# A change to a kernel

A Trainium2 kernel in Tile. Each change is traced through the code before it is run; then its result is given, and at the end why.

## The inputs

From the reference program:

~~~python
D_MODEL = 1024
BATCH = 1
SEQ = 256
DEPTH = 1
HEAD_DIM = 64
SB_HEADS = 8
MB_HEADS = 8
SB_WIDTH = SB_HEADS * HEAD_DIM
MB_WIDTH = MB_HEADS * HEAD_DIM
SB_QBLOCK = 128
MB_BLOCK = 256
MB_TOPK = 3
MB_QCHUNK = 64
REL_BUCKETS = 32
REL_MAX_DIST = 128
IN_WIDTH = 3 * SB_WIDTH + 3 * MB_WIDTH + 2 * D_MODEL
N_EXPERTS = 64
N_GROUPS = 8
TOPK_GROUPS = 4
TOPK_EXPERTS = 8
EXPERT_FF = 256
SHARED_FF = 256
ROUTED_SCALE = 2.5
MOE_ROW_BLOCK = 256
N_MOD = 6
EPS = 1e-6
NEG = -1e30
D_CONV = D_MODEL
CONV_WIDTH = 3
MLA_HEADS = 8
QK_NOPE = 128
QK_ROPE = 64
V_HEAD = 128
Q_LORA = 256
KV_LORA = 128
ROPE_THETA = 10000.0
Q_BLOCK = 128
MEM_LEN = 256
MEM_HEADS = 4
MEM_HEAD_DIM = D_MODEL // MEM_HEADS
N_EXPERTS_2 = 16
EXPERT_FF_2 = 1024
CAPACITY_FACTOR = 2
IN_COLS = 3 * D_CONV + Q_LORA + KV_LORA + QK_ROPE + 2 * D_MODEL
_drawn_inputs = setup_inputs
def setup_inputs(seed=0):
    out = dict(first_inputs(seed))
    for name, value in second_inputs(seed + 1).items():
        if name != "x":
            out[name + "_2"] = value
    return out
def setup_inputs(seed=0):
    import zlib
    import numpy as np
    out = dict(_drawn_inputs(seed))
    spreads = {}
    factors = {'norm_mix_g_2': 2.917,
     'conv_b_2': 4.249,
     'q_norm_g_2': 8.0,
     'kv_norm_g_2': 8.0,
     'b_gate_2': 8.0,
     'norm_mem_g_2': 8.0,
     'norm_memkv_g_2': 8.0,
     'norm_moe_g_2': 10.209,
     'norm_final_g_2': 8.031}
    for name, (base, spread) in spreads.items():
        noise = np.random.default_rng([zlib.crc32(name.encode()), seed]).standard_normal(out[name].shape)
        drawn = base * np.exp(spread * noise) if base else spread * noise
        out[name] = __import__('jax').numpy.asarray(drawn.astype(out[name].dtype))
    for name, factor in factors.items():
        out[name] = (out[name] * factor).astype(out[name].dtype)
    return out
~~~

## The kernel

This version passes the check below. Parts that the changes do not touch are left out, as marked.

~~~python
import math
from collections import deque
from contextlib import ExitStack, nullcontext
import numpy as np
import concourse.bass as bass
import concourse.tile as tile
from concourse import mybir
from concourse.masks import make_identity
F32 = mybir.dt.float32
F32R = mybir.dt.float32r
BF16 = mybir.dt.bfloat16
I32 = mybir.dt.int32
AF = mybir.ActivationFunctionType
ALU = mybir.AluOpType
AX = mybir.AxisListType.X
PSUM = bass.MemoryType.PSUM
DRAM = bass.MemoryType.DRAM
P = 128
T = 256
D = 1024
KD = D // P
# ... lines 22 to 38 stand in the diff
            out.append(g)
    return out
GROUP_PAIRS = _group_pairs()
TAP = None
def tap(nc, name, ap):
    if TAP is not None and name in TAP:
        nc.sync.dma_start(TAP[name], ap)
def body(tc, I, out):
    nc = tc.nc
    ctx = ExitStack()
    const = ctx.enter_context(tc.tile_pool(name="const", bufs=1))
    dram = ctx.enter_context(tc.tile_pool(name="dram", bufs=1, space=DRAM))
# ... lines 51 to 54 left out
    def bank(tag="d"):
        return banks["pool"].tile([P, 512], F32, name="ps_" + tag, tag=tag, bufs=banks["bufs"][tag])
    def big(slot, shape, dt, name):
        return const.tile(shape, dt, name=name, tag=f"m{slot}")
# ... lines 59 to 65 left out
    lanes = deque()
    def ring_tile():
        w = big(lanes[0], [P, 2048], F32, "w")
        lanes.rotate(-1)
        return w
    def add_lanes(*ids):
        lanes.extend(ids)
    def drop_lanes(*ids):
        for i in ids:
            lanes.remove(i)
    def load(src):
        w = ring_tile()
        w = w[:, :src.shape[-1]]
        nc.sync.dma_start(w, src)
        return w
    def cload(name, shape, dt=F32, eng=None):
        t = const.tile(shape, dt, name="c_" + name)
        (eng or nc.scalar).dma_start(t, I[name])
        return t
    vec = cload("vec", list(I["vec"].shape), eng=nc.sync)
    xT = big(0, [P, KD, T], F32, "xT")
    def col(name, n):
        o = VEC[name]
        return vec[:, o:o + n]
    ident = const.tile([P, P], F32, name="ident")
    make_identity(nc, ident)
# ... lines 92 to 96 left out
    nc.vector.tensor_add(ident2, ident[:, :64], ident[:, 64:])
    ident32 = const.tile([P, 32], F32, name="ident32")
    nc.vector.tensor_add(ident32, ident2[:, :32], ident2[:, 32:])
    iota = col("iota", P)
    iotac = col("iotac", 1)
    slotc = lambda n: col("iotac" if n == 1 else f"slot{n}", 1)
    own = lambda n: col(f"own{n}", 2 * n)
    before = const.tile([P, T], BF16, name="before")
    nc.gpsimd.memset(before, 1.0)
    nc.gpsimd.affine_select(out=before, in_=before, pattern=[[1, T]], base=0, channel_multiplier=-1,
                            compare_op=ALU.is_gt, fill=0.0)
    after = const.tile([64, 64], F32, name="after")
    nc.gpsimd.memset(after, 1.0)
    nc.gpsimd.affine_select(out=after, in_=after, pattern=[[-1, 64]], base=0, channel_multiplier=1,
                            compare_op=ALU.is_gt, fill=0.0)
# ... lines 112 to 114 left out
    def squares(pool, acc, src, ks, scale=None, eng=None):
        for k in ks:
            sq = acc if k == 0 else pool.tile([P, T], F32, name="sq", tag="t1", bufs=5)
            last = nc.scalar.activation(sq, src[:, k], AF.Square, scale=1.0 if scale is None else scale[:, k:k + 1])
            if k:
                (eng or nc.gpsimd).tensor_add(acc, acc, sq)
        return last
    def token_sums(acc):
        ps = bank("t")
# ... lines 124 to 126 left out
    def rsqrt_of(pool, ms, width, after=None):
# ... lines 128 to 138 left out
        nc.scalar.activation(y, y, AF.Exp, scale=-0.5)
# ... lines 140 to 146 left out
        ps = bank(tag)
# ... lines 148 to 151 left out
    def order(late, early):
        tc.add_manual_dep(late.ins, early.ins.name,
# ... lines 154 to 167 left out
    def split(src, hi, lo, eng=nc.vector):
# ... lines 169 to 195 left out
        def chunk(self, w, nk, ncols, eng=nc.vector):
# ... lines 197 to 226 left out
    mem_k = big(1, [P, KD, T], F32, "mem_k")
# ... lines 228 to 237 left out
    def ada(ps, u, first, last, pair):
        for half in range(2):
            w = load(I["w_ada"][2 * pair + half]).rearrange("p (k n) -> p k n", k=4)
            for j in range(4):
                mm = nc.tensor.matmul(ps[32 * j:32 * j + 32], scz[:, 4 * half + j, 31 - u:63 - u], w[:, j],
# ... lines 243 to 254 left out
    hm = big(2, [P, KD, T], F32, "hm")
# ... lines 256 to 270 left out
    rmc = const.tile([P, 2], F32, name="rmc")
# ... lines 272 to 296 left out
    for i in range(4):
        mm = ada(ps_a, i, i == 0, i == 3, i)
# ... lines 299 to 305 left out
    bias = big(11, [P, 8, 256], F32, "bias")
    for i in range(4):
        ps = bank("t")
# ... lines 309 to 323 left out
    caprow = const.tile([1, 64], F32, name="caprow")
    nc.gpsimd.dma_start(caprow, I["caprow"])
    qk = {}
    for nm, slot in (("sb", 3), ("mb", 4)):
# ... lines 328 to 375 left out
    def scores(lhs, rhs, n, i0, l0, nl, r0, nr, stop=True):
# ... lines 377 to 383 left out
    def softplus(ps, nq, name):
# ... lines 385 to 387 left out
        nc.scalar.activation(t, t, AF.Exp, scale=-1.0)
        nc.scalar.activation(t, t, AF.Ln, bias=1.0)
        sp = (keep() if nq == P else spl()).rearrange("p (h q) -> p h q", q=nq)
        nc.vector.scalar_tensor_tensor(sp.rearrange("p h q -> p (h q)"), f, 0.0, t, op0=ALU.max, op1=ALU.add)
        nc.gpsimd.affine_select(out=sp, in_=sp, pattern=[[0, 512 // nq], [1, nq]], base=0, channel_multiplier=-1,
                                compare_op=ALU.is_gt, fill=0.0)
        return sp
    def stick(ps, nq):
        a = (keep() if nq == P else aTs()).rearrange("p (h q) -> p h q", q=nq)
        nc.scalar.activation(a, ps, AF.Exp)
        nc.gpsimd.affine_select(out=a, in_=a, pattern=[[0, 512 // nq], [1, nq]], base=0, channel_multiplier=-1,
                                compare_op=ALU.is_gt, fill=0.0)
        return a
    def av(nm, v, j, a0, a1):
        ps = bank("t").rearrange("p (a t) -> p a t", a=2)
# ... lines 403 to 429 left out
    def mb_p(n, i0, qb):
        nk = P * (qb + 1)
        pss = scores(qk["q_mb"], qk["k_mb"], n, i0, qb * P, P, 0, nk)
        ps_ = []
        for r in range(2):
            s = pa.tile([P, n, nk], F32, name="mb_s", tag="t512", bufs=3)
            nc.vector.tensor_add(s, pss[r], bias[:, 2 * i0 + r:2 * (i0 + n - 1) + r + 1:2, T - nk:])
            m = pa.tile([P, n], F32, name="mb_m", tag="mbm", bufs=4)
            nc.vector.reduce_max(m, s, axis=AX)
            nc.vector.tensor_scalar(m, m, -1.0, 0.0, op0=ALU.mult, op1=ALU.add)
            l = pa.tile([P, n], F32, name="mb_l", tag="mbl", bufs=4)
            for i in range(n):
                nc.scalar.activation(s[:, i], s[:, i], AF.Exp, bias=m[:, i:i + 1], accum_out=l[:, i:i + 1])
            nc.vector.reciprocal(l, l)
            p = (keep() if nk == P else spl()).rearrange("p (h q) -> p h q", h=n)
            for i in range(n):
                nc.gpsimd.tensor_scalar(p[:, i], s[:, i], l[:, i:i + 1], 0.0, op0=ALU.mult, op1=ALU.add)
            ps_.append(p)
# ... lines 448 to 450 left out
    for j in range(2):
        p1 = mb_p(2, 2 * j, 1)
        a0 = []
        for r in range(2):
            ps = bank("t").rearrange("p (h q) -> p h q", h=2)
            for i in range(2):
                nc.tensor.transpose(ps[:, i, :P], p0[r][:, 2 * j + i], ident)
                nc.tensor.transpose(ps[:, i, P:], p1[r][:, i, :P], ident)
            a = aTs().rearrange("p (h q) -> p h q", h=2)
            nc.vector.tensor_copy(a, ps)
            a0.append(a)
        ps = bank("t").rearrange("p (h q) -> p h q", h=4)
        for r in range(2):
            for i in range(2):
                nc.tensor.transpose(ps[:, 2 * r + i], p1[r][:, i, P:], ident)
# ... lines 466 to 472 stand in the diff
        g_chunk(sg_sb[:, 2 * c:2 * c + 2], c, raw=True)
        more_ada()
    nc.scalar.activation(sg_sb, sg_sb, AF.Sigmoid)
    ada_cols(ps_a2, 4, 8)
    A2 = const.tile([P, KD], F32, name="A2")
    nc.vector.scalar_tensor_tensor(A2, mod[:, 4], 1.0, col("norm2_g", KD), op0=ALU.add, op1=ALU.mult)
    B2 = mod[:, 3]
    ps = bank("t")
# ... lines 481 to 494 left out
    for c in range(2):
        gts = []
        for u in range(2):
            gts.append(gmb().rearrange("p (a t) -> p a t", a=2))
# ... lines 499 to 505 left out
    b2row = big(6, [P, D], F32, "b2row")
    for q in range(2):
        ps = bank("t")
        for k in range(4):
            nc.tensor.matmul(ps[:, k * P:(k + 1) * P], B2[:, 4 * q + k:4 * q + k + 1].to_broadcast([P, P]), ident,
                             start=True, stop=True)
        nc.vector.tensor_copy(b2row[:, q * 512:(q + 1) * 512], ps)
    hx = big(7, [P, KD, T + 1], F32, "hx")
    nc.vector.tensor_copy(hx[:, :, T], B2)
    h2 = hx[:, :, :T]
    acc = pa.tile([P, T], F32, name="acc", tag="acc", bufs=2)
    ps_lg = bank("s")
    for c in range(4):
        def ev_x(j, ps):
            for a in range(2):
                k = 2 * c + a
                nc.vector.scalar_tensor_tensor(xT[:, k], ps[:, a], mod[:, 2, k:k + 1], xT[:, k],
                                               op0=ALU.mult, op1=ALU.add)
        SP.feat(I["w_out"][c], m_hi, m_lo, 256, KD, ev_x)
        squares(pa, acc, xT, (2 * c, 2 * c + 1), eng=nc.vector if c == 3 else nc.gpsimd)
        for k in (2 * c, 2 * c + 1):
            r = 64 * (k % 2)
            nc.tensor.matmul(ps_lg[r:r + 64, :T], wra[:, k], xT[:, k], start=(k < 2), stop=(k >= KD - 2),
# ... lines 529 to 538 stand in the diff
    lgT = pa.tile([P, T], F32, name="lgT")
    nc.vector.tensor_copy(lgT, ps_lg[:, :T])
    ps = bank("t").rearrange("p (b e) -> p b e", b=2)
    score = const.tile([P, 2, 64], F32, name="score")
    for b in range(2):
        nc.tensor.matmul(ps[:, b, :64], lgT[:, b * P:(b + 1) * P], ident2, start=True, stop=True)
        nc.vector.scalar_tensor_tensor(score[:, b], ps[:, b, :64], r2[:, b:b + 1], b0, op0=ALU.mult, op1=ALU.add)
    r2row = rows(const.tile([P, T], F32, name="r2row"), r2)
    b1.close()
    b2 = ExitStack()
    open_banks(b2, "b2", d=1, t=2, g=1, u=1, y=2, c=1)
# ... lines 550 to 562 stand in the diff
    for b in range(2):
        for q in range(2):
            s = slice(q * 512, (q + 1) * 512)
            t = pe.tile([P, 512], F32, name="htt", tag="yy")
            nc.scalar.activation(t, raws[2 * b + q], AF.Copy, scale=r2c[:, b:b + 1])
# ... lines 568 to 589 left out
    nc.vector.tensor_scalar(gn, gm, 1.0, -NEG, op0=ALU.subtract, op1=ALU.mult)
# ... lines 591 to 603 left out
    nc.vector.tensor_copy(selb, sel)
    cc = pm.tile([64, 1], F32, name="cc")
    ps = bank("t").rearrange("p (u e) -> p u e", u=2)
    for b in range(2):
# ... lines 608 to 616 stand in the diff
    nc.vector.tensor_scalar(same, crow, cc, 0.0, op0=ALU.is_equal, op1=ALU.add)
    nc.vector.tensor_mul(same, same, after)
    nc.vector.tensor_add(gtr, gtr, same)
    pos = pm.tile([64, 1], F32, name="pos")
    nc.vector.reduce_sum(pos, gtr, axis=AX)
    perm = pm.tile([64, 64], F32, name="perm")
    nc.vector.tensor_scalar(perm, iota[:64, :64], pos, 0.0, op0=ALU.is_equal, op1=ALU.add)
    permb = pm.tile([64, 64], BF16, name="permb")
    nc.vector.tensor_copy(permb, perm)
    ec = pm.tile([64, 2, 32], F32, name="ec")
    nc.vector.tensor_copy(ec[:, 0], iotac[:64].to_broadcast([64, 32]))
    nc.vector.tensor_copy(ec[:, 1], cc.to_broadcast([64, 32]))
    ps = bank("t").rearrange("p (u n) -> p u n", u=2)
    for u in range(2):
        idx_pe = nc.tensor.matmul(ps[:32, u, :64], ec[:, u], perm, start=True, stop=True)
# ... lines 632 to 637 left out
    ws = pm.tile([P, 2], F32, name="ws")
    nc.vector.reduce_sum(ws, wt, axis=AX)
    nc.vector.reciprocal(ws, ws)
    for b in range(2):
        nc.vector.tensor_scalar(wt[:, b], wt[:, b], ws[:, b:b + 1], 2.5, op0=ALU.mult, op1=ALU.mult)
    ps = bank("t")
    nc.tensor.matmul(ps[:64, :T], selb[:, 0], before, start=True, stop=False)
    nc.tensor.matmul(ps[:64, P:T], selb[:, 1], before[:, :P], start=False, stop=True)
    ps2 = bank("t").rearrange("p (u t) -> p u t", u=2)
# ... lines 647 to 652 stand in the diff
    rkT = pm.tile([64, T], F32, name="rkT")
    nc.vector.scalar_tensor_tensor(rkT, ps[:64, :T], 1.0, selT, op0=ALU.add, op1=ALU.mult)
    nc.vector.tensor_scalar(rkT, rkT, 1.0, 0.0, op0=ALU.subtract, op1=ALU.add)
    rkTb = pm.tile([64, T], BF16, name="rkTb")
    nc.vector.tensor_copy(rkTb, rkT)
    over = pm.tile([1, 64], F32, name="over")
    nc.vector.tensor_tensor(over, cso, caprow, op=ALU.is_gt)
    flag = pm.tile([1, 1], F32, name="flag")
    nc.vector.reduce_max(flag, over, axis=AX)
    flagi = pm.tile([1, 1], I32, name="flagi")
    nc.vector.tensor_copy(flagi, flag)
# ... lines 664 to 732 stand in the diff
        src = tensor[bass.ds(reg, 1)] if half is None else tensor[bass.ds(reg, 1), half]
        issued.append(nc.sync.dma_start(w, src.rearrange("e p n -> p (e n)")).ins)
# ... lines 735 to 741 stand in the diff
            cap = P // n
            for b in range(2):
                g_dve[:] = [nc.vector.tensor_tensor(
                    G[:, b, g].rearrange("p (e s) -> p e s", e=n),
                    iota[:, None, :cap].to_broadcast([P, n, cap]),
                    rkS[:, b, i0:i0 + n, None].to_broadcast([P, n, cap]), op=ALU.is_equal)]
        return G
    def expert_pair(groups, G):
        xg = big(xgs[0], [P, KD, 2 * P], F32, "xg")
        xgs.rotate(1)
# ... lines 752 to 759 left out
            nc.scalar.copy(xg[:, 2 * q:2 * q + 2], ps)
        for g, (i0, n) in enumerate(groups):
            expert_group(i0, n, G[:, :, g], xg[:, :, g * P:(g + 1) * P])
    def expert_group(i0, n, G, xg):
# ... lines 764 to 770 stand in the diff
        ps = bank("t")
        for j in range(n):
            c = permb[:, i0 + j:i0 + j + 1]
            nc.tensor.matmul(ps[cap * j:cap * (j + 1), :T],
# ... lines 775 to 777 left out
        nc.vector.tensor_scalar(S, ps[:, :T], slotc(n), 0.0, op0=ALU.is_equal, op1=ALU.add)
        ps = bank("t")
        for b in range(2):
            nc.tensor.matmul(ps[:, :2 * n], G[:, b], wS[:, b, i0:i0 + n].rearrange("p e u -> p (e u)"),
                             start=(b == 0), stop=(b == 1))
        wsl = pe.tile([P, 1], F32, name="wsl", tag="wsl")
        if n > 1:
            wm = pe.tile([P, 2 * n], F32, name="wm", tag="wm")
            nc.vector.tensor_mul(wm, ps[:, :2 * n], own(n))
            nc.vector.reduce_sum(wsl, wm, axis=AX)
        else:
# ... lines 789 to 803 stand in the diff
        nc.vector.scalar_tensor_tensor(act, pg[:, 256:], wsl, sl, op0=ALU.mult, op1=ALU.mult)
        pt = bank("t")
        for f in range(2):
# ... lines 807 to 813 stand in the diff
        for h in range(2):
            py = bank("y")
            for f in range(2):
                for j in range(n):
                    nc.tensor.matmul(py[cap * j:cap * (j + 1)], aT[:, f, cap * j:cap * (j + 1)],
                                     wd[j][:, f, h * 512:(h + 1) * 512], start=(f == 0), stop=(f == 1), **tp(j))
            split(py, yh[:, h * 512:(h + 1) * 512], yl[:, h * 512:(h + 1) * 512])
        for q in range(KD // 2):
# ... lines 822 to 826 left out
            if i0 == GROUP_PAIRS[0][0][0]:
                nc.vector.tensor_copy(y1[:, 2 * q:2 * q + 2], ps)
            else:
                nc.vector.tensor_add(y1[:, 2 * q:2 * q + 2], ps, y1[:, 2 * q:2 * q + 2])
    G = slots(GROUP_PAIRS[0])
# ... lines 832 to 859 stand in the diff
        h2 = big(xgs[0], [P, KD, T], F32, "h2")
        for k in range(KD):
            nc.vector.scalar_tensor_tensor(h2[:, k], xT[:, k], A2[:, k:k + 1], r2row, op0=ALU.mult, op1=ALU.mult)
            nc.scalar.activation(h2[:, k], h2[:, k], AF.Identity, bias=B2[:, k:k + 1])
        with tc.For_i(0, 64, 1) as e:
            wc = pe.tile([P, 2], F32, name="wc", tag="wsl2")
            nc.sync.dma_start(wc, wov_d[bass.ds(e, 1)].rearrange("e (b p) -> p (e b)", p=P))
            ws = [eload(I["w_gu"], e, half).rearrange("p (k n) -> p k n", k=4) for half in range(2)]
            wd = eload(I["w_down_e"], e, None).rearrange("p (f n) -> p f n", f=2)
            aT = pe.tile([P, 2, T], F32, name="aTf", tag="yy")
            for b in range(2):
                pg = bank("u")
                for k in range(KD):
                    nc.tensor.matmul(pg, h2[:, k, b * P:(b + 1) * P], ws[k // 4][:, k % 4],
                                     start=(k == 0), stop=(k == KD - 1))
                sl = pe.tile([P, 256], F32, name="slf", tag="sl")
                nc.scalar.activation(sl, pg[:, :256], AF.Silu)
                act = pe.tile([P, 256], F32, name="actf", tag="act")
                nc.vector.scalar_tensor_tensor(act, pg[:, 256:], wc[:, b:b + 1], sl, op0=ALU.mult, op1=ALU.mult)
                pt = bank("t").rearrange("p (f s) -> p f s", f=2)
                for f in range(2):
                    nc.tensor.transpose(pt[:, f, :P], act[:, f * P:(f + 1) * P], ident)
                nc.vector.tensor_copy(aT[:, :, b * P:(b + 1) * P], pt[:, :, :P])
            for q in range(KD // 2):
                ps = bank("c").rearrange("p (a t) -> p a t", a=2)
                for a in range(2):
                    k = 2 * q + a
                    for f in range(2):
                        nc.tensor.matmul(ps[:, a], wd[:, f, k * P:(k + 1) * P], aT[:, f], start=(f == 0),
                                         stop=(f == 1))
                nc.vector.tensor_add(y1[:, 2 * q:2 * q + 2], ps, y1[:, 2 * q:2 * q + 2])
    del issued[:]
    for gp in GROUP_PAIRS[FB:]:
        expert_pair(gp, slots(gp))
    tap(nc, "y1", y1)
# ... lines 895 to 901 stand in the diff
    nc.gpsimd.dma_start(cos2, I["cos"])
    sin2 = pb.tile([P, T], F32, name="sin2")
    nc.gpsimd.dma_start(sin2, I["sin"])
    fg = col("final_g", KD)
    fgm = pb.tile([P, KD], F32, name="fgm")
    nc.vector.tensor_mul(fgm, fg, col("norm_mix_g", KD))
    h_hi = big(8, [P, KD, T], F32R, "h_hi")
    h_lo = big(9, [P, KD, T], F32R, "h_lo")
    def scaled_split(k, g):
        nc.scalar.activation(h_hi[:, k], xT[:, k], AF.Copy, scale=g[:, k:k + 1])
        nc.vector.scalar_tensor_tensor(h_lo[:, k], xT[:, k], g[:, k:k + 1], h_hi.bitcast(F32)[:, k],
                                       op0=ALU.mult, op1=ALU.subtract)
    for k in range(KD):
        nc.vector.scalar_tensor_tensor(xT[:, k], y1[:, k], mod[:, 5, k:k + 1], xT[:, k], op0=ALU.mult, op1=ALU.add)
        scaled_split(k, fgm)
    acc, acc2 = [pb.tile([P, T], F32, name="acc", tag="acc", bufs=2) for _ in range(2)]
    squares(pb, acc, xT, range(KD))
    last = squares(pb, acc2, xT, range(KD), scale=fg, eng=nc.vector)
    r1 = rsqrt_of(pb, token_sums(acc), D, last)
    m2 = pb.tile([P, 2], F32, name="m2")
    nc.vector.tensor_mul(m2, r1, r1)
    nc.vector.tensor_mul(m2, m2, token_sums(acc2))
    r12 = rsqrt_of(pb, m2, D)
# ... lines 925 to 953 left out
    def conv():
        for c in range(4):
# ... lines 956 to 959 left out
            def ev_v(j, ps):
# ... lines 961 to 963 left out
                for a in range(2):
                    k = 2 * c + a
                    cw = lambda u: col("conv_w", 24)[:, 8 * u + k:8 * u + k + 1]
                    y = yc[:, a]
                    nc.scalar.activation(y, vp[:, a, 1:T + 1], AF.Identity, scale=cw(1),
                                         bias=col("conv_b", KD)[:, k:k + 1])
                    nc.vector.scalar_tensor_tensor(y, vp[:, a, 0:T], cw(0), y, op0=ALU.mult, op1=ALU.add)
                    nc.vector.scalar_tensor_tensor(y, vp[:, a, 2:T + 2], cw(2), y, op0=ALU.mult, op1=ALU.add)
# ... lines 972 to 977 left out
            yield
            SP.feat(I["w_in2"][8 + c], h_hi, h_lo, 256, KD, ev_v)
            yield
            SP.feat(I["w_in2"][4 + c], h_hi, h_lo, 256, KD, ev_gb)
            yield
    cv = conv()
    for _ in range(2):
        next(cv)
    def low_norm(src, g, nk, width, into):
        r = rstd_of(pb, src, nk, width)
        for k in range(nk):
            hk = pb.tile([P, T], F32, name="hk", tag="t1", bufs=5)
            nc.vector.scalar_tensor_tensor(hk, src[:, k], g[:, k:k + 1], r, op0=ALU.mult, op1=ALU.mult)
# ... lines 991 to 993 left out
    cq_hi, cq_lo = low_norm(cq, col("q_norm_g", 2), 2, 256, (low[:, 0:2], low[:, 2:4]))
    ck_hi, ck_lo = low_norm(ckv, col("kv_norm_g", 1), 1, 128, (low[:, 4:5], low[:, 5:6]))
    next(cv)
# ... lines 997 to 999 left out
    v_ml = big(13, [P, 2, D], F32, "v_ml")
# ... lines 1001 to 1003 left out
    wk = load(I["w_ukv"])
# ... lines 1005 to 1010 left out
    def softmax(pool, ps, scale):
        m = pool.tile([P, 2], F32, name="sm_m", tag="smm", bufs=4)
        nc.vector.reduce_max(m, ps, axis=AX)
        nc.vector.tensor_scalar(m, m, -scale, 0.0, op0=ALU.mult, op1=ALU.add)
        l = pool.tile([P, 2], F32, name="sm_l", tag="sml", bufs=4)
        p = tsm().rearrange("p (b n) -> p b n", b=2)
        for b in range(2):
            nc.scalar.activation(p[:, b], ps[:, b], AF.Exp, bias=m[:, b:b + 1], scale=scale,
                                 accum_out=l[:, b:b + 1])
        nc.vector.reciprocal(l, l)
        for b in range(2):
            nc.gpsimd.tensor_scalar(p[:, b], p[:, b], l[:, b:b + 1], 0.0, op0=ALU.mult, op1=ALU.add)
        return p
    def flipped(p):
        pt = bank("t").rearrange("p (c q) -> p c q", c=2)
        for c in range(2):
            for b in range(2):
                nc.tensor.transpose(pt[:, c, b * P:(b + 1) * P], p[:, b, c * P:(c + 1) * P], ident)
# ... lines 1029 to 1031 left out
    for h in range(8):
        ps = bank("s").rearrange("p (b n) -> p b n", b=2)
# ... lines 1034 to 1038 left out
        next(cv, None)
# ... lines 1040 to 1044 left out
    for _ in cv:
        pass
    r1r = rows(pb.tile([P, T], F32, name="r1r"), r1)
    for k in range(KD):
        nc.vector.scalar_tensor_tensor(xT[:, k], xT[:, k], fg[:, k:k + 1], r1r, op0=ALU.mult, op1=ALU.mult)
    tap(nc, "xmid", xT)
# ... lines 1051 to 1056 stand in the diff
        def ev_sg(dst, c0):
            def f(j, ps):
                nc.vector.tensor_mul(dst, ps, rb)
                for a in range(2):
                    nc.scalar.activation(dst[:, a], dst[:, a], AF.Sigmoid,
                                         bias=col("b_gate", 16)[:, c0 + a:c0 + a + 1])
# ... lines 1063 to 1073 left out
    add_lanes(7, 20)
# ... lines 1075 to 1077 left out
    for c in range(4):
        def ev(j, ps):
            nc.vector.tensor_add(xT[:, 2 * c:2 * c + 2], ps, xT[:, 2 * c:2 * c + 2])
            for k in (2 * c, 2 * c + 1):
                scaled_split(k, col("norm_mem_g", KD))
# ... lines 1083 to 1085 left out
    add_lanes(11, 12)
    rm = rsqrt_of(pb, token_sums(acc), D, last)
# ... lines 1088 to 1091 left out
    def mem_scores(h):
        ps = bank("s").rearrange("p (b n) -> p b n", b=2)
        for b in range(2):
            for u in range(2):
                nc.tensor.matmul(ps[:, b], qm[:, 2 * h + u, b * P:(b + 1) * P], mem_k[:, 2 * h + u],
                                 start=(u == 0), stop=(u == 1))
        return softmax(pb, ps, 1.0 / 16.0)
    def mem_out(h, p):
        a = flipped(p)
        po = bank("t").rearrange("p (u q) -> p u q", u=2)
        for u in range(2):
            for c in range(2):
                nc.tensor.matmul(po[:, u], mem_v[:, c, (2 * h + u) * P:(2 * h + u + 1) * P], a[:, c],
# ... lines 1105 to 1123 left out
    for c in range(4):
# ... lines 1125 to 1127 left out
        squares(pb, acc, xT, (2 * c, 2 * c + 1), eng=nc.vector if c == 3 else nc.gpsimd)
        for k in (2 * c, 2 * c + 1):
            nc.scalar.activation(h3[:, k], xT[:, k], AF.Copy, scale=col("norm_moe_g", KD)[:, k:k + 1])
# ... lines 1131 to 1135 left out
    nc.vector.tensor_copy(r3, rsqrt_of(pb, token_sums(acc), D))
# ... lines 1137 to 1140 left out
    ps = bank("t").rearrange("p (b e) -> p b e", b=2)
# ... lines 1142 to 1148 left out
    pm = b4.enter_context(tc.tile_pool(name="pm2", bufs=1))
# ... lines 1150 to 1152 left out
    nc.vector.reduce_max(mx, lg2, axis=AX)
# ... lines 1154 to 1161 left out
    ps = bank("t")
# ... lines 1163 to 1185 left out
    ps = bank("t").rearrange("p (b e) -> p b e", b=2)
# ... lines 1187 to 1190 left out
    G = big(15, [P, 2, E2, C2E], F32R, "G2")
# ... lines 1192 to 1198 left out
    ps = bank("t").rearrange("p (q n) -> p q n", q=4)
# ... lines 1200 to 1207 left out
    nc.vector.reduce_sum(wqs, wq, axis=AX)
    ps = bank("t").rearrange("p (e q) -> p e q", e=4)
# ... lines 1210 to 1229 left out
        ps = bank("g")
# ... lines 1231 to 1237 left out
        ps = bank("t")
# ... lines 1239 to 1259 left out
        py = bank("y")
# ... lines 1261 to 1284 left out
    r = rstd_of(pm, xT, KD, D, table=True, fast=True)
    of = big(10, [P, KD, T], F32, "of")
    for k in range(KD):
        nc.vector.scalar_tensor_tensor(of[:, k], xT[:, k], col("norm_final_g", KD)[:, k:k + 1], r,
                                       op0=ALU.mult, op1=ALU.mult)
# ... lines 1290 to 1297 left out
def _chunks(w, nk, ncols, pmajor):
    n = w.shape[1]
    w = w.reshape(P, nk, n) if pmajor else w.reshape(nk, P, n).transpose(1, 0, 2)
    return np.ascontiguousarray(
        w.reshape(P, nk, n // ncols, ncols).transpose(2, 0, 1, 3).reshape(n // ncols, P, nk * ncols))
def _t5_tables():
    dist = 255 - np.arange(384)
    n = np.maximum(dist, 0)
    nf = np.maximum(n, 1).astype(np.float32)
    large = 16 + (np.log(nf / np.float32(16)) / np.float32(math.log(8.0)) * np.float32(16)).astype(np.int32)
    b = np.where(n < 16, n, np.minimum(large, 31))
    oneh = (b[None, :] == np.arange(32)[:, None]) & (dist >= 0)[None, :]
    mask = np.where(dist >= 0, 0.0, NEG).astype(np.float32)
    return oneh.astype(np.float32), np.ascontiguousarray(np.broadcast_to(mask, (8, 384)))
def _rope_tables():
    inv = 1.0 / (np.float32(10000.0) ** (np.arange(0, 64, 2, dtype=np.float32) / np.float32(64)))
    ang = inv.astype(np.float32)[:, None] * np.arange(T, dtype=np.float32)[None]
    c, s = np.cos(ang), np.sin(ang)
    return (np.ascontiguousarray(np.concatenate([c, c, c, c]).astype(np.float32)),
            np.ascontiguousarray(np.concatenate([-s, s, -s, s]).astype(np.float32)))
def layout(inp):
    g = {k: np.asarray(v) for k, v in inp.items()}
    o = {}
    o["xT"] = np.ascontiguousarray(g["x"][0].T).reshape(P, KD, T)
    cols = []
    def addv(name, a):
        VEC[name] = sum(c.shape[1] for c in cols)
        cols.append(a)
    addv("c", g["c"][0].reshape(P, KD))
    addv("b_ada", g["b_ada"][0].reshape(6, P, KD).transpose(1, 0, 2).reshape(P, 48))
    for nm in ("norm1_g", "norm2_g"):
        addv(nm, g[nm][0].reshape(P, KD))
    addv("final_g", g["final_g"].reshape(P, KD))
    for nm in ("norm_mix_g", "norm_mem_g", "norm_memkv_g", "norm_moe_g"):
        addv(nm, g[nm + "_2"][0].reshape(P, KD))
    addv("norm_final_g", g["norm_final_g_2"].reshape(P, KD))
    addv("q_norm_g", g["q_norm_g_2"][0].reshape(2, P).T)
    addv("kv_norm_g", g["kv_norm_g_2"][0].reshape(1, P).T)
    addv("conv_w", g["conv_w_2"][0].reshape(24, P).T)
    addv("conv_b", g["conv_b_2"][0].reshape(KD, P).T)
    addv("b_gate", g["b_gate_2"][0].reshape(16, P).T)
    o["memT"] = np.ascontiguousarray(g["mem_2"][0].T).reshape(P, KD, T)
    w2 = g["w_in_2"][0]
    w2 = np.concatenate([w2[:, :3520], w2[:, 3456:3520], w2[:, 3520:]], axis=1)
# ... lines 1342 to 1349 left out
    o["w_ukv"] = np.ascontiguousarray(ukv.transpose(0, 2, 1, 3)).reshape(P, 2048)
    o["cos"], o["sin"] = _rope_tables()
    o["w_mem_q"] = _chunks(g["w_mem_q_2"][0], KD, 256, True)
    o["w_mem_kv"] = _chunks(g["w_mem_kv_2"][0], KD, 256, True)
    o["w_mem_out"] = _chunks(_perm_out(g["w_mem_out_2"][0]), KD, 256, False)
    o["w_router2"] = np.ascontiguousarray(g["w_router_2"][0].reshape(P, KD, 16))
    gu = np.stack([g["w_exp_gate_2"][0].reshape(16, P, KD, 4, 256), g["w_exp_up_2"][0].reshape(16, P, KD, 4, 256)],
                  axis=4)
    o["w_gu2"] = np.ascontiguousarray(gu.transpose(0, 2, 1, 3, 4, 5)).reshape(16, KD, P, 2048)
    o["w_down2"] = np.ascontiguousarray(
        _perm_out(g["w_exp_down_2"][0]).reshape(16, 4, 2, P, D).transpose(0, 1, 3, 2, 4)).reshape(16, 4, P, 2 * D)
    pidx = np.arange(P)
    addv("iotac", pidx[:, None].astype(np.float32))
    for n in (2, 4):
        cap = P // n
# ... lines 1365 to 1372 stand in the diff
    o["w_gu"] = np.ascontiguousarray(
        gu.reshape(N_EXP, P, 2, 4, 512).transpose(0, 2, 1, 3, 4)).reshape(N_EXP, 2, P, 2048)
    o["w_down_e"] = np.ascontiguousarray(
        _perm_out(g["w_down_e"][0]).reshape(N_EXP, 2, P, D).transpose(0, 2, 1, 3)).reshape(N_EXP, P, 2 * D)
# ... lines 1377 to 1382 stand in the diff
    o["w_ada"] = np.ascontiguousarray(wa).reshape(24, P, 2048)
    o["w_in"] = _chunks(g["w_in"][0], KD, 256, True)
    o["w_branch_sb"] = _chunks(g["w_branch_sb"][0], 4, 512, False)
    o["w_branch_mb"] = _chunks(g["w_branch_mb"][0], 4, 512, False)
    o["w_out"] = _chunks(_perm_out(g["w_out"][0]), KD, 256, False)
    oneh, dmask = _t5_tables()
    o["t5"] = np.zeros((32, 776), np.float32)
# ... lines 1390 to 1393 left out
def kernel(**inputs):
    import concourse.bacc as bacc
    from concourse.bass_utils import run_bass_kernel_spmd
    nc = bacc.Bacc("TRN2", target_bir_lowering=False, num_devices=1)
    arrays = {k: np.ascontiguousarray(v) for k, v in layout(inputs).items()}
# ... lines 1399 to 1405 left out
    return np.ascontiguousarray(y.reshape(D, T).T)[None]
~~~

## The check

Each version is built for the chip and then run in the instruction-level simulator with its race detector on. The run must end, and the outputs must be finite and agree with the reference within bounds. A version can fail by a data race, a semaphore race, a deadlock, NaN or inf, wrong values, a read of memory that it has not written, or a refusal by the build. The simulator fills memory that was never written with NaN and refuses most reads of bytes that still belong to an earlier tile. Tile gives a tile its slot at its first write; tiles of one tag take their slots in the order in which the code first writes them, while other ready work may be reordered; a deadlock over slots is found when the kernel is built.

## Change 1, to the kernel above

~~~diff
--- before.py
+++ after.py
@@ -22,17 +22,18 @@
 EPS = 1e-6
 NEG = -1e30
 FB = 9
+FILL = {1: (0,), 2: (1, 0), 4: (2,)}
 N_EXP = 64
-N1, N2 = 4, 36
+NF, N1, N2 = 2, 4, 34
 CAP1, CAP2, CAP4 = 128, 64, 32
 def _group_pairs():
-    s = [(i, 1) for i in range(N1)]
-    p = [(N1 + 2 * i, 2) for i in range(N2 // 2)]
-    q = [(N1 + N2 + 4 * i, 4) for i in range((N_EXP - N1 - N2) // 4)]
+    s = [(NF + i, 1) for i in range(N1)]
+    p = [(0, NF)] + [(NF + N1 + 2 * i, 2) for i in range(N2 // 2)]
+    q = [(NF + N1 + N2 + 4 * i, 4) for i in range((N_EXP - NF - N1 - N2) // 4)]
     out = []
     while s or p or q:
         g = []
-        for lst in (p, p) if len(out) < 4 or (len(p) > 2 and len(out) % 2) or not q else (q, s if s else p):
+        for lst in (p, p) if len(out) < 4 or not q or (len(out) % 2 and len(p) - 2 >= len(q) - len(s)) else (q, s or p):
             if lst:
                 g.append(lst.pop(0))
         if g:
@@ -466,7 +467,9 @@
         a1 = aTs().rearrange("p (h q) -> p h q", h=4)
         nc.vector.tensor_copy(a1, ps)
         av("mb", v_mb, j, a0, [a1[:, 2 * r:2 * r + 2] for r in range(2)])
-    add_lanes(10, 12, 13)
+    mem_kd = dram.tile([P, KD, T], F32, name="mem_kd")
+    nc.sync.dma_start(mem_kd, mem_k)
+    add_lanes(10, 12, 13, 1)
     gmb = quarters(11, "gmb")
     sg_sb = big(7, [P, KD, T], F32, "sg_sb")
     for c in range(4):
@@ -529,10 +532,21 @@
                              tile_position=(0, r))
             nc.scalar.activation(h2[:, k], xT[:, k], AF.Copy, scale=A2[:, k:k + 1])
     tap(nc, "x1", xT)
-    drop_lanes(10, 12, 13)
-    wv = [big(10 + c, [P, 2048], F32, "wv") for c in range(4)]
-    for c in range(4):
-        nc.sync.dma_start(wv[c], I["w_mem_kv"][4 + c])
+    drop_lanes(10)
+    wide = deque((10, 11, 16))
+    extra = deque([I["w_mem_kv"][4 + c] for c in range(4)] + [I["w_up_sh"], I["w_down_sh"]])
+    parked = deque()
+    def park(eng=nc.gpsimd):
+        if extra:
+            w = big(wide[0], [P, 2048], F32, "wx")
+            wide.rotate(-1)
+            eng.dma_start(w, extra.popleft())
+            parked.append(w)
+    for _ in range(2):
+        park(nc.sync)
+    shg = load(I["w_gate_sh"])
+    fixed = [load(I["w_gu"][e, u]) for u in range(2) for e in range(NF)] + [load(I["w_down_e"][e]) for e in range(NF)]
+    park(nc.sync)
     r2 = rsqrt_of(pa, token_sums(acc), D, sig_last[0])
     r2c = const.tile([P, 2], F32, name="r2c")
     nc.gpsimd.tensor_copy(r2c, r2)
@@ -550,13 +564,78 @@
     pm = b2.enter_context(tc.tile_pool(name="pm", bufs=1))
     pe = b2.enter_context(tc.tile_pool(name="pe", bufs=2))
     y1 = big(6, [P, KD, T], F32, "y1")
+    sgl = pm.tile([P, 2, T], F32, name="sgl")
+    sgb = pm.tile([P, 2, 2], F32, name="sgb")
+    def shared(ps, w, a):
+        w = w.rearrange("p (k n) -> p k n", k=KD)
+        for k in range(KD):
+            nc.tensor.matmul(ps[:, :T + 1], w[:, k, a * P:(a + 1) * P], hx[:, k], start=(k == 0), stop=(k == KD - 1))
+            yield
+    def shared_act(u, a, ps):
+        b = sgb[:, u, a:a + 1]
+        nc.vector.tensor_copy(b, ps[:, T:T + 1])
+        t = pe.tile([P, T], F32, name="sgt", tag="act")
+        nc.vector.tensor_mul(t, ps[:, :T], r2row)
+        if u == 0:
+            nc.scalar.activation(sgl[:, a], t, AF.Silu, bias=b)
+        else:
+            nc.vector.scalar_tensor_tensor(sgl[:, a], t, b, sgl[:, a], op0=ALU.add, op1=ALU.mult)
+    mem_v = None
+    def values():
+        nonlocal mem_v
+        mem_v = big(5, [P, 2, D], F32, "mem_v")
+        for c in range(4):
+            w = parked.popleft().rearrange("p (k n) -> p k n", k=KD)
+            for b in range(2):
+                ps = bank("d")
+                for k in range(KD):
+                    nc.tensor.matmul(ps[:, :256], hm[:, k, b * P:(b + 1) * P], w[:, k], start=(k == 0),
+                                     stop=(k == KD - 1))
+                    if k < KD - 1:
+                        yield
+                nc.scalar.activation(mem_v[:, b, 256 * c:256 * c + 256], ps[:, :256], AF.Copy, scale=rmc[:, b:b + 1])
+                if b == 0:
+                    yield
+            yield park
+    def shared_down():
+        w = parked.popleft().rearrange("p (f n) -> p f n", f=2)
+        for j in range(4):
+            ps = bank("d").rearrange("p (a t) -> p a t", a=2)
+            for a in range(2):
+                o = (2 * j + a) * P
+                for f in range(2):
+                    nc.tensor.matmul(ps[:, a], w[:, f, o:o + P], sgl[:, f], start=(f == 0), stop=(f == 1))
+                    yield
+            nc.vector.tensor_add(y1[:, 2 * j:2 * j + 2], ps, y1[:, 2 * j:2 * j + 2])
+    def pieces():
+        for a in range(2):
+            yield from shared(gate[a], shg, a)
+        yield from values()
+        add_lanes(2, 10)
+        w = parked.popleft()
+        for a in range(2):
+            ps = bank("d")
+            yield from shared(ps, w, a)
+            shared_act(1, a, ps)
+        add_lanes(11, 7)
+        yield from shared_down()
+        add_lanes(16)
+    gate = [bank("y") for _ in range(2)]
+    todo = pieces()
+    def fill(after, n=1):
+        for _ in range(n):
+            with tc.issue_after(after.ins):
+                then = next(todo, None)
+            if then:
+                then()
     raws = []
     for b in range(2):
         for q in range(2):
             ps = bank("cdug"[2 * b + q])
             for k in range(4):
-                nc.tensor.transpose(ps[:, k * P:(k + 1) * P], h2[:, 4 * q + k, b * P:(b + 1) * P], ident)
+                raw_pe = nc.tensor.transpose(ps[:, k * P:(k + 1) * P], h2[:, 4 * q + k, b * P:(b + 1) * P], ident)
             raws.append(ps)
+    fill(raw_pe, 5)
     score_act = nc.scalar.activation(score, score, AF.Sigmoid)
     ht_hi = big(8, [P, 2, D], F32R, "ht_hi")
     ht_lo = big(9, [P, 2, D], F32R, "ht_lo")
@@ -608,9 +687,10 @@
         nc.tensor.matmul(ps[:64, 0, :64], onesb[:, :64], selb[:, b], start=(b == 0), stop=(b == 1))
     for b in range(2):
         count_pe = nc.tensor.matmul(ps[:64, 1, :1], selb[:, b], onesb[:, :1], start=(b == 0), stop=(b == 1))
-    nc.vector.tensor_copy(cc, ps[:64, 1, :1])
+    fill(count_pe, 5)
+    nc.vector.tensor_add(cc, ps[:64, 1, :1], col("first_c", 1)[:64])
     crow = pm.tile([64, 64], F32, name="crow")
-    nc.vector.tensor_copy(crow, ps[:64, 0, :64])
+    nc.vector.tensor_add(crow, ps[:64, 0, :64], col("first_r", 64)[:64])
     gtr = pm.tile([64, 64], F32, name="gtr")
     nc.vector.tensor_scalar(gtr, crow, cc, 0.0, op0=ALU.is_gt, op1=ALU.add)
     same = pm.tile([64, 64], F32, name="same")
@@ -647,6 +727,7 @@
     for b in range(2):
         nc.tensor.transpose(ps2[:64, 0, b * P:(b + 1) * P], sel[:, b], ident)
         rank_pe = nc.tensor.transpose(ps2[:64, 1, b * P:(b + 1) * P], wt[:, b], ident)
+    fill(rank_pe, 4)
     sw = pm.tile([64, 2, T], F32, name="sw")
     nc.vector.tensor_copy(sw, ps2[:64])
     selT, wT = sw[:, 0], sw[:, 1]
@@ -664,69 +745,24 @@
     ps = bank("t").rearrange("p (u b n) -> p u b n", u=2, b=2)
     for b in range(2):
         nc.tensor.matmul(ps[:, 0, b, :64], rkT[:, b * P:(b + 1) * P], perm, start=True, stop=True)
-        nc.tensor.matmul(ps[:, 1, b, :64], wT[:, b * P:(b + 1) * P], perm, start=True, stop=True)
+        last_pe = nc.tensor.matmul(ps[:, 1, b, :64], wT[:, b * P:(b + 1) * P], perm, start=True, stop=True)
+    fill(last_pe, 6)
     rkS = pm.tile([P, 2, 64], F32, name="rkS")
     nc.vector.tensor_copy(rkS, ps[:, 0, :, :64])
     wS = pm.tile([P, 2, 64, 2], F32R, name="wS")
     nc.scalar.copy(wS[:, :, :, 0], ps[:, 1, :, :64])
     nc.vector.tensor_sub(wS[:, :, :, 1], ps[:, 1, :, :64], wS.bitcast(F32)[:, :, :, 0])
     capc = pm.tile([64, 1], F32, name="capc")
-    lt = pm.tile([64, 2], F32, name="lt")
-    nc.vector.tensor_scalar(lt[:, 0:1], pos, float(N1), float(CAP1 - CAP2), op0=ALU.is_lt, op1=ALU.mult)
-    nc.vector.tensor_scalar(lt[:, 1:2], pos, float(N1 + N2), float(CAP2 - CAP4), op0=ALU.is_lt, op1=ALU.mult)
-    nc.vector.tensor_add(capc, lt[:, 0:1], lt[:, 1:2])
+    lt = pm.tile([64, 3], F32, name="lt")
+    nc.vector.tensor_scalar(lt[:, 0:1], pos, float(NF + N1), float(CAP1 - CAP2), op0=ALU.is_lt, op1=ALU.mult)
+    nc.vector.tensor_scalar(lt[:, 1:2], pos, float(NF + N1 + N2), float(CAP2 - CAP4), op0=ALU.is_lt, op1=ALU.mult)
+    nc.vector.tensor_scalar(lt[:, 2:3], pos, float(NF), float(CAP2 - CAP1), op0=ALU.is_lt, op1=ALU.mult)
+    nc.vector.reduce_sum(capc, lt, axis=AX)
     nc.vector.tensor_scalar(capc, capc, float(CAP4), 0.0, op0=ALU.add, op1=ALU.add)
     wov = pm.tile([64, T], F32, name="wov")
     nc.vector.scalar_tensor_tensor(wov, rkT, capc, wT, op0=ALU.is_ge, op1=ALU.mult)
     wov_d = dram.tile([64, T], F32, name="wov_d")
     nc.gpsimd.dma_start(wov_d, wov)
-    sgl = pm.tile([P, 2, T], F32, name="sgl")
-    sgb = pm.tile([P, 2, 2], F32, name="sgb")
-    def shared(ps, u, a):
-        w = shw[u].rearrange("p (k n) -> p k n", k=KD)
-        for k in range(KD):
-            nc.tensor.matmul(ps[:, :T + 1], w[:, k, a * P:(a + 1) * P], hx[:, k], start=(k == 0), stop=(k == KD - 1))
-            yield
-    def shared_act(u, a, ps):
-        b = sgb[:, u, a:a + 1]
-        nc.vector.tensor_copy(b, ps[:, T:T + 1])
-        t = pe.tile([P, T], F32, name="sgt", tag="act")
-        nc.vector.tensor_mul(t, ps[:, :T], r2row)
-        if u == 0:
-            nc.scalar.activation(sgl[:, a], t, AF.Silu, bias=b)
-        else:
-            nc.vector.scalar_tensor_tensor(sgl[:, a], t, b, sgl[:, a], op0=ALU.add, op1=ALU.mult)
-    shw = [load(I["w_gate_sh"])]
-    gate = [bank("y") for _ in range(2)]
-    list(shared(gate[0], 0, 0))
-    with tc.issue_after(rank_pe.ins):
-        list(shared(gate[1], 0, 1))
-    mem_v = None
-    def values():
-        nonlocal mem_v
-        mem_v = big(5, [P, 2, D], F32, "mem_v")
-        for c in range(4):
-            w = wv[c].rearrange("p (k n) -> p k n", k=KD)
-            for b in range(2):
-                ps = bank("d")
-                for k in range(KD):
-                    nc.tensor.matmul(ps[:, :256], hm[:, k, b * P:(b + 1) * P], w[:, k], start=(k == 0),
-                                     stop=(k == KD - 1))
-                    if k < KD - 1:
-                        yield
-                nc.scalar.activation(mem_v[:, b, 256 * c:256 * c + 256], ps[:, :256], AF.Copy, scale=rmc[:, b:b + 1])
-                yield
-    def shared_down():
-        w = shw[2].rearrange("p (f n) -> p f n", f=2)
-        for j in range(4):
-            ps = bank("d").rearrange("p (a t) -> p a t", a=2)
-            for a in range(2):
-                o = (2 * j + a) * P
-                for f in range(2):
-                    nc.tensor.matmul(ps[:, a], w[:, f, o:o + P], sgl[:, f], start=(f == 0), stop=(f == 1))
-                    yield
-            nc.vector.tensor_add(y1[:, 2 * j:2 * j + 2], ps, y1[:, 2 * j:2 * j + 2])
-    add_lanes(16)
     xgs, yys = deque((3, 4)), deque((14, 15))
     def eload(tensor, reg, half):
         w = ring_tile()
@@ -735,7 +771,6 @@
         return w
     issued = []
     g_dve = []
-    todo = iter(())
     def slots(groups):
         G = pe.tile([P, 2, 2, P], F32R, name="G", tag="G")
         for g, (i0, n) in enumerate(groups):
@@ -764,7 +799,7 @@
         cap = P // n
         tp = lambda j: dict(tile_position=(0, cap * j)) if n > 1 else {}
         regs, first = [], []
-        for j in range(n):
+        for j in range(n if i0 else 0):
             with tc.issue_after(issued[-8]) if len(issued) >= 8 else nullcontext():
                 regs.append(nc.sync.value_load(idx[0:1, i0 + j:i0 + j + 1], min_val=0, max_val=63))
             first.append(eload(I["w_gu"], regs[j], 0))
@@ -789,15 +824,17 @@
             nc.vector.reduce_sum(wsl, ps[:, :2], axis=AX)
         pg = bank("u")
         for half in range(2):
-            ws = [w.rearrange("p (k n) -> p k n", k=4)
-                  for w in (first if half == 0 else [eload(I["w_gu"], r, 1) for r in regs])]
+            if i0 == 0:
+                ws = fixed[NF * half:NF * half + NF]
+            else:
+                ws = first if half == 0 else [eload(I["w_gu"], r, 1) for r in regs]
+            ws = [w.rearrange("p (k n) -> p k n", k=4) for w in ws]
             for k in range(4):
                 for j in range(n):
                     mm = nc.tensor.matmul(pg[cap * j:cap * (j + 1)], xg[:, 4 * half + k, cap * j:cap * (j + 1)],
                                      ws[j][:, k], start=(half == 0 and k == 0), stop=(half == 1 and k == 3),
                                      **tp(j))
-                with tc.issue_after(mm.ins):
-                    next(todo, None)
+                fill(mm, FILL[n][k % len(FILL[n])])
         sl = pe.tile([P, 256], F32, name="sl", tag="sl")
         nc.scalar.activation(sl, pg[:, :256], AF.Silu)
         act = pe.tile([P, 256], F32, name="act", tag="act")
@@ -807,7 +844,8 @@
             nc.tensor.transpose(pt[:, f * P:(f + 1) * P], act[:, f * P:(f + 1) * P], ident)
         aT = pe.tile([P, 2, P], F32, name="aT2", tag="aT2")
         nc.scalar.copy(aT.rearrange("p f s -> p (f s)"), pt[:, :256])
-        wd = [eload(I["w_down_e"], r, None).rearrange("p (f n) -> p f n", f=2) for r in regs]
+        wd = fixed[2 * NF:] if i0 == 0 else [eload(I["w_down_e"], r, None) for r in regs]
+        wd = [w.rearrange("p (f n) -> p f n", f=2) for w in wd]
         yy = big(yys[0], [P, 2, D], F32R, "yy")
         yys.rotate(1)
         yh, yl = yy[:, 0], yy[:, 1]
@@ -832,28 +870,14 @@
     with tc.issue_after(g_dve[0].ins):
         for a in range(2):
             shared_act(0, a, gate[a])
-    free = {2: (12,), 3: (13, 2), 4: (10,), 5: (11,)}
-    def pieces():
-        yield from values()
-        for a in range(2):
-            ps = bank("d")
-            yield from shared(ps, 1, a)
-            shared_act(1, a, ps)
-        yield from shared_down()
-    todo = pieces()
-    add_lanes(4, 15)
+    lanes.extendleft((15, 4))
     for i, gp in enumerate(GROUP_PAIRS[:FB]):
         expert_pair(gp, G)
         if i == 0:
             drop_lanes(4, 15)
-        if i < 2:
-            shw.append(big(10 + i, [P, 2048], F32, "shw"))
-            nc.sync.dma_start(shw[-1], I[("w_up_sh", "w_down_sh")[i]])
-        add_lanes(*free.get(i, ()))
         if i + 1 < FB:
             G = slots(GROUP_PAIRS[i + 1])
-    for _ in todo:
-        pass
+    print('left', len(list(todo)))
     todo = iter(())
     fl = nc.values_load(flagi[0:1, 0:1], min_val=0, max_val=1)
     with tc.If(fl > 0):
@@ -895,7 +919,7 @@
     b2.close()
     b3 = ExitStack()
     open_banks(b3, "b3", d=2, s=3, t=3)
-    drop_lanes(2, 10, 11, 12, 13, 20)
+    drop_lanes(1, 2, 7, 10, 11, 12, 13, 20)
     SP = Split(3, 4, 14)
     pb = b3.enter_context(tc.tile_pool(name="pb", bufs=1))
     cos2 = pb.tile([P, T], F32, name="cos2")
@@ -1051,6 +1075,8 @@
     m_hi = big(11, [P, KD, T], F32R, "m_hi")
     m_lo = big(12, [P, KD, T], F32R, "m_lo")
     add_lanes(13)
+    mem_k = big(1, [P, KD, T], F32, "mem_k")
+    nc.sync.dma_start(mem_k, mem_kd)
     for c in range(4):
         s = slice(2 * c, 2 * c + 2)
         gc_, gm_ = [t512().rearrange("p (a t) -> p a t", a=2) for _ in range(2)]
@@ -1365,8 +1391,10 @@
         addv(f"slot{n}", (pidx % cap)[:, None].astype(np.float32))
         addv(f"own{n}", (pidx[:, None] // cap == np.arange(2 * n)[None] // 2).astype(np.float32))
     addv("iota", np.broadcast_to(np.arange(P, dtype=np.float32), (P, P)))
-    caps = np.where(np.arange(64) < N1, CAP1, np.where(np.arange(64) < N1 + N2, CAP2, CAP4))
-    o["caprow"] = caps.astype(np.float32)[None]
+    e = np.arange(64)
+    first = np.where(e < NF, 1000 * (NF - e), 0).astype(np.float32)
+    caps = np.where(e < NF, CAP2, np.where(e < NF + N1, CAP1, np.where(e < NF + N1 + N2, CAP2, CAP4)))
+    o["caprow"] = (first + caps).astype(np.float32)[None]
     o["w_router"] = g["w_router"][0].reshape(P, KD, N_EXP)
     o["router_bias"] = g["router_bias"]
     gu = np.concatenate([g["w_gate_e"][0], g["w_up_e"][0]], axis=-1)
@@ -1377,6 +1405,10 @@
     o["w_gate_sh"] = _chunks(g["w_gate_sh"][0], KD, 256, True)[0]
     o["w_up_sh"] = _chunks(g["w_up_sh"][0], KD, 256, True)[0]
     o["w_down_sh"] = _chunks(_perm_out(g["w_down_sh"][0]), 2, D, False)[0]
+    e = np.arange(P)
+    first = np.where(e < NF, 1000 * (NF - e), 0).astype(np.float32)
+    addv("first_c", first[:, None])
+    addv("first_r", np.broadcast_to(first[:64], (P, 64)))
     o["vec"] = np.ascontiguousarray(np.concatenate(cols, axis=1))
     wa = g["w_ada"][0].reshape(D, 6, P, KD).swapaxes(-1, -2).reshape(D, 6 * D)
     wa = wa.reshape(P, 2, 4, 12, 512).transpose(3, 1, 0, 2, 4)
~~~

### Trace

1. Hunks in order.
 - `FILL`, `NF, N1, N2 = 2, 4, 34` and a new `_group_pairs` fix experts 0 and 1 as the first group.
 - `mem_k` (slot 1) is saved to DRAM tile `mem_kd`, and lane 1 is added.
 - `park` loads into slots 10, 11, 16; seven ring loads (`shg`, six `fixed`) follow.
 - `pieces()` moves earlier; `gate` takes the two "y" banks; `fill` is called after `raw_pe`, `count_pe`, `rank_pe`, `last_pe`.
 - `cc` and `crow` gain `first_c`/`first_r`; `lt` grows to three columns.
 - `expert_group` uses `fixed` when `i0 == 0`.
 - The lane additions of the pair loop are replaced; the leftover drain becomes `len(list(todo))`.
 - Lanes 1 and 7 are dropped for b3; `mem_k` is reloaded; `caprow`, `first_c`, `first_r` are laid out.

2. Does the new grouping cover every expert position once? `s` has positions 2..5. `p` has (0,2) and 17 pairs from 6 to 39. `q` has (64-40)/4 = 6 quads from 40 to 63. Four trips take (p,p), leaving p=10. Trip 4 takes q and s; trip 5 is odd with 10-2=8 >= 5-3=2, so (p,p). Trip 6 is q,s; trip 7 is 6 >= 2, so (p,p); trip 8 is q,s. Trip 9: 4 >= 3-1, (p,p). Trip 10: q,s, emptying s. Trip 11: 2 >= 2, (p,p), leaving p=2, q=2. Trips 12 and 13 take q and p. That is 14 trips with nothing left over or repeated, and the first group is (0,2).

3. Do positions 0 and 1 really hold experts 0 and 1? `first` is 2000 and 1000; counts are at most 256. So the comparison `crow > cc` gives expert 0 position 0 and expert 1 position 1. The values stay below 2^24, so the compares are exact. Both `cc` and `crow` get the same offset, on the vector engine with a single PSUM input, which the Trainium skill allows. `vec` carries the columns because `addv` runs before the concatenation.

4. Do capacities agree? For `pos` < 2: 64+32-64+32 = 64 = CAP2, as n=2 gives cap 64. For 2..5: 64+32+32 = 128. For 6..39: 64. Above: 32. `caprow` is `first + caps`, and the sorted counts drawn from `ec[:, 1]` hold the same `first`. So an offset does not raise `flag` by itself. The making of `cso` is left out, but `ec` is copied from `cc`.

5. Are the right weights used? `fixed` is [u0e0, u0e1, u1e0, u1e1, d0, d1]. Half 0 takes [0:2], half 1 [2:4], `wd` takes [4:6]. The shapes are [P, 2048], rearranged as before. With `i0 == 0`, `regs` is empty and nothing else reads it in the printed lines.

6. Can the ring overwrite a held tile? Seven loads are made after `drop_lanes(10)`. Lanes 12, 13, 1 and 20 are in the ring by the printed adds and the later `drop_lanes`; the rest of the base lanes are in left-out lines. A shorter ring would only make a later load wait for readers of `shg` or an early `fixed` tile. Those readers (gate matmuls, group 0) need no later sync load, as `wv2` is first consumed in the third value chunk, well after group 0. No cycle appears.

7. How many pieces are there, and are they spent? Gate gives 16 yields. `values` gives, per c, 7+1 for b=0 and 7+1 (`park`) for b=1: 64 over four. The up projection gives 16 and `shared_down` 16. Total 112, with one more `next` for the tail. Fills before the pairs: 5+5+4+6 = 20. An n=2 group spends 4, n=4 spends 16, n=1 none. Pairs 0..3 spend 32 (52); pair 4 16 (68); pair 5 8 (76); pair 6 16 (92); pair 7 8 (100); pair 8 16 (116). 116 exceeds 113, so no `park` result is swallowed by `list(todo)`, and the last `y1` add and `add_lanes(16)` have happened.

8. Is the gate done before `shared_act(0, ...)`? After 14 fills the last pre-pair fill issues matmuls 15 and 16, then value matmuls for k = 0..3. All 16 gate matmuls precede the reads in code. `hx` is complete: column T from `B2`, the rest from the Copy activations. The "y" banks get no other printed user before the experts' `py`. The value matmuls use bank "d", whose `raws[1]` is read by the `htt` activation earlier in code.

9. Do parked tiles come in order? Slots: wv0→10, wv1→11, wv2→16, all from sync. After c=0 wv3→10, after c=1 `w_up_sh`→11, after c=2 `w_down_sh`→16; after c=3 `extra` is empty. Each target's last reader has been written out already. `popleft` yields wv0..wv3, up, down. Slot 10 becomes a lane after values, 11 after the up projection, 16 after the down one. The former occupant of 16 is in left-out lines; printed live tiles such as `hm` 2, `b2row` 6 and `hx` 7 are elsewhere.

10. Lanes 2 and 7: `hm` is last read in values, before `add_lanes(2, 10)`. `hx` is last read by the up projection, before `add_lanes(11, 7)`. Both additions run in traced order.

11. Slots 4 and 15 while lent as lanes: `extendleft((15, 4))` puts 4, 15 first. Group 0 makes no ring load, so group 1 puts its two half-0 tiles there. `yy` of group 1 takes 15, written after those matmuls. `xg` of pair 1 takes 4 after the pair. Readers come before the next writer in both.

12. Does `shared_down` add to an unwritten `y1`? Its first add falls after 16+64+16 pieces and so beyond pair 0, whose group 0 copies into `y1`.

13. Does `mem_k` survive? It is stored to `mem_kd` before lane 1 is added, lane 1 is dropped at b3, and the tile is reloaded ahead of `mem_scores`, whose closure takes the rebound name. The DRAM write and read are tracked by tile. Whether left-out lines touch `mem_k` between cannot be seen.

14. Space: `vec` grows by 65 columns, 260 bytes per partition, and `lt` by 4; the large slots are reused.

15. Weighing: no printed step yields a fault. The riskiest new access is the parked and fixed weights sharing ring slots with held tiles; `wide.rotate(-1)` and the 116-against-113 count close it. The remaining doubt is the hidden slot 16 and base lanes. The forecast is a pass.

Verdict before the run: it passes the check (chance of passing: 82 in 100).

### Result

The version passed the check.

## Why change 1 passed

A near version deadlocked:

~~~text
DeadlockException: Deadlock detected!
Tile wx_4198 (needed by I-4199, InstDMACopy from kernel.py::543) is waiting for a slot of tag 'm16' of pool 'const' (bufs=1); all of that tag's slots are held by wx_2746.
Tile G_4624 (needed by I-4625, InstTensorTensor from kernel.py::776) is waiting for a slot of tag 'G' (without tag= or offset=, a tile's tag is its name) of pool 'pe' (bufs=2); all of that tag's slots are held by G_4046, G_4354.
Tile w_4183 (needed by I-4184, InstDMACopy from kernel.py::767) is waiting for a slot of tag 'm2' of pool 'const' (bufs=1); all of that tag's slots are held by hm_97.
[cut]
~~~

From that version to this one:

~~~diff
--- before.py
+++ after.py
@@ -612,4 +612,5 @@
             yield from shared(gate[a], shg, a)
         yield from values()
+        add_lanes(2, 10)
         w = parked.popleft()
         for a in range(2):
@@ -617,5 +618,7 @@
             yield from shared(ps, w, a)
             shared_act(1, a, ps)
+        add_lanes(11, 7)
         yield from shared_down()
+        add_lanes(16)
     gate = [bank("y") for _ in range(2)]
     todo = pieces()
@@ -868,5 +871,4 @@
         for a in range(2):
             shared_act(0, a, gate[a])
-    free = {3: (2, 10), 4: (11, 7), 5: (16,)}
     lanes.extendleft((15, 4))
     for i, gp in enumerate(GROUP_PAIRS[:FB]):
@@ -874,5 +876,4 @@
         if i == 0:
             drop_lanes(4, 15)
-        add_lanes(*free.get(i, ()))
         if i + 1 < FB:
             G = slots(GROUP_PAIRS[i + 1])
~~~

The easiest place to break is the release of held slots to the weight ring. `hm` sits in slot 2 and is read by the matmuls of `values()`. A ring load into slot 2 written before those matmuls waits for them, while `fill(mm, ...)` places them behind expert matmuls that need such loads.

The code's numbers: 20 pieces run before the pairs, and pairs 0 to 3 spend 32 more, 52 in all. The gate takes 16 and `values()` 64, so it ends on the 81st `next`, inside pair 6. The near version's `free = {3: (2, 10), ...}` opened slot 2 after 52. Its message shows that: `w_4183` waits for `m2`, held by `hm_97`. `wx_4198` waits for `m16`, held by `wx_2746`; by the parking order this is likely the `w_down_sh` load, asked for at piece 64, waiting on the third value weight. `G_4624` looks like a follow-on.

Here `add_lanes(2, 10)` stands after `yield from values()`, `add_lanes(11, 7)` after the up projection and `add_lanes(16)` after `shared_down()`. No ring load can take such a slot before its last reader is written. The deciding rule comes from the stated checker rules and the message: one slot per `m` tag (bufs=1), given in the order of first writes and held until the last reader of the tile in it.

The trace in hindsight. The forecast was right. Step 10 decided it: it ties lanes 2 and 7 to the last reads of `hm` and `hx`. Step 7's counts, 116 against 113, recount correctly. Step 15 ranks the parked and fixed weights as the riskiest access and cites `wide.rotate(-1)`; the near version shows that the lane additions carried the risk. Steps 6, 9 and 13 rested partly on left-out lines: the base lanes, the former tile of slot 16 and any other use of `mem_k`. The pass settles these for the simulator and the build, with nothing shown about the chip.

To carry over. When held slots are handed to a weight ring while interleaved work still reads them, count the pieces issued and check that each slot is added only after its last reader is written.
